# A change to a kernel

A Trainium2 kernel in Tile. Each change is traced through the code before it is run; then its result is given, and at the end why.

## The inputs

From the reference program:

~~~python
D_MODEL = 1024
BATCH = 1
SEQ = 512
DEPTH = 2
N_MEM = 256
NORM_EPS = 1e-6
NEG_INF = -1e30
ATTN_BLOCK = 128
LRU_WIDTH = 1024
LRU_BLOCKS = 16
LRU_BLOCK_DIM = LRU_WIDTH // LRU_BLOCKS
CONV_WIDTH = 4
LRU_C = 8.0
LRU_A_MIN = 0.9
LRU_A_MAX = 0.999
DIL_GROUPS = ((128, 1), (512, 4), (2048, 16))
DIL_HEADS = 4
DIL_HEAD_DIM = 128
DIL_WIDTH = DIL_HEADS * DIL_HEAD_DIM
DIL_QKV = len(DIL_GROUPS) * DIL_WIDTH
MEM_HEADS = 4
MEM_HEAD_DIM = 64
MEM_WIDTH = MEM_HEADS * MEM_HEAD_DIM
NSA_HEADS = 16
NSA_KV_GROUPS = 2
NSA_HEADS_PER_GROUP = NSA_HEADS // NSA_KV_GROUPS
NSA_HEAD_DIM = 64
NSA_WIDTH = NSA_HEADS * NSA_HEAD_DIM
NSA_KV = NSA_KV_GROUPS * NSA_HEAD_DIM
CMP_BLOCK = 32
CMP_STRIDE = 16
SLC_BLOCK = 64
SLC_TOP_N = 8
WIN_SIZE = 512
PHI_HIDDEN = 256
SEL_FORCE = 1e6
N_EVEN = (DEPTH + 1) // 2
N_ODD = DEPTH // 2
HAWK_IN_SPLITS = (LRU_WIDTH, LRU_WIDTH, DIL_QKV, DIL_QKV, DIL_QKV, DIL_WIDTH, MEM_WIDTH, MEM_WIDTH)
HAWK_IN = sum(HAWK_IN_SPLITS)
MEM_LEN = 256
def setup_inputs(seed=0):
    out = dict(first_inputs(seed))
    for name, value in second_inputs(seed + 1).items():
        if name != "x":
            out[name + "_2"] = value
    return out
def setup_inputs(seed=0):
    import zlib
    import numpy as np
    out = dict(_drawn_inputs(seed))
    spreads = {}
    factors = {'hawk_norm': 5.693,
     'hawk_gate_a_b': 8.0,
     'hawk_gate_x_b': 8.0,
     'hawk_mem_norm': 8.0,
     'nsa_norm': 7.273,
     'nsa_pe_k': 8.0,
     'nsa_pe_v': 2.949,
     'nsa_mem_norm': 8.0,
     'mem_2': 3.609,
     'lambda_q1_2': 4.649,
     'lambda_k1_2': 4.924,
     'lambda_q2_2': 8.0,
     'lambda_k2_2': 6.804,
     'diff_subln_g_2': 38.924,
     'w_mem_kv_2': 3.529,
     'w_br_mem_2': 3.528,
     'router_bias_2': 6.895}
    for name, (base, spread) in spreads.items():
        noise = np.random.default_rng([zlib.crc32(name.encode()), seed]).standard_normal(out[name].shape)
        drawn = base * np.exp(spread * noise) if base else spread * noise
        out[name] = __import__('jax').numpy.asarray(drawn.astype(out[name].dtype))
    for name, factor in factors.items():
        out[name] = (out[name] * factor).astype(out[name].dtype)
    return out
~~~

## The kernel

This version passes the check below. Parts that the changes do not touch are left out, as marked.

~~~python
import math
from contextlib import ExitStack, contextmanager
import concourse.bass as bass
import concourse.tile as tile
from concourse import mybir
from concourse.masks import make_identity
F32 = mybir.dt.float32
F32R = mybir.dt.float32r
BF16 = mybir.dt.bfloat16
I32 = mybir.dt.int32
AF = mybir.ActivationFunctionType
OP = mybir.AluOpType
AX = mybir.AxisListType
PSUM = bass.MemoryType.PSUM
DRAM = bass.MemoryType.DRAM
P = 128
T = 512
D = 1024
# ... lines 19 to 26 left out
    0.0007498941849917173, 0.000562341301701963, 0.0004216965171508491, 0.0003162277571391314,
    0.00023713737027719617, 0.00017782794020604342, 0.0001333521504420787]
ALPHA = 4.0 ** 0.25
N_OV = 7
# ... lines 31 to 37 stand in the diff
    def __init__(self, tc, I, es):
        self.tc, self.nc, self.I = tc, tc.nc, I
        pool = lambda name, bufs=1, **kw: es.enter_context(tc.tile_pool(name=name, bufs=bufs, **kw))
        self.cp = pool("const")
        self.wp = pool("work")
# ... lines 43 to 46 left out
    def phase(self, name, t2, e=0, r=0, pj=3, ps=2, pt=2, po=1):
        old = getattr(self, "ph", None), getattr(self, "pp", None), getattr(self, "bufs", None)
        self.bufs = {"t2": t2, "e": e, "r": r, "pj": pj, "ps": ps, "pt": pt, "po": po}
        with self.tc.tile_pool(name=name, bufs=1) as self.ph:
            with self.tc.tile_pool(name=name + "p", bufs=1, space=PSUM) as self.pp:
                yield
        self.ph, self.pp, self.bufs = old
    def t2(self, dt=F32, name="t"):
        return self.ph.tile([P, 512], dt, name=name, tag="t2", bufs=self.bufs["t2"])
    def rt(self, name="r", dt=F32):
        return self.ph.tile([P, 512], dt, name=name, tag="r", bufs=self.bufs["r"])
    def et(self, name="e"):
        return self.ph.tile([P, 1280], F32, name=name, tag="e", bufs=self.bufs["e"])
    def xt(self):
        t = self.wp.tile([P, 2, 512], F32R, name="x", tag="xt", bufs=8)
        return t[:, 0], t[:, 1]
    def x2(self):
        return [self.t2(F32, "x") for _ in range(2)]
    def small(self, shape, dt=F32, name="s", bufs=3):
        return self.ph.tile([P] + list(shape), dt, name=name, tag=name, bufs=bufs)
    def pj(self, name="pj"):
        return self.pp.tile([P, 512], F32, name=name, tag="pj", bufs=self.bufs["pj"])
    def ps(self, name="ps"):
        return self.pp.tile([P, 512], F32, name=name, tag="ps", bufs=self.bufs["ps"])
    def pt(self, name="pt"):
        return self.pp.tile([P, 512], F32, name=name, tag="pt", bufs=self.bufs["pt"])
    def po(self, name="po"):
        return self.pp.tile([P, 512], F32, name=name, tag="po", bufs=self.bufs["po"])
    def hi(self, out, src, scale=1.0, bias=None):
        if bias is not None or not isinstance(scale, float):
            self.nc.scalar.activation(out, src, AF.Identity, bias=0.0 if bias is None else bias, scale=scale)
        elif scale == 1.0:
            self.nc.scalar.copy(out, src)
        else:
            self.nc.scalar.activation(out, src, AF.Copy, scale=scale)
    def lo(self, out, src, h, scale=1.0):
        if isinstance(scale, float) and scale == 1.0:
            self.nc.vector.tensor_tensor(out, src, h.bitcast(F32), op=OP.subtract)
        else:
            self.nc.vector.scalar_tensor_tensor(out, src, scale, h.bitcast(F32), op0=OP.mult, op1=OP.subtract)
    def split(self, src, scale=1.0, name="y"):
        h, l = self.t2(F32R, name + "h"), self.t2(F32R, name + "l")
        n = src.shape[-1]
        self.hi(h[:, :n], src, scale)
        self.lo(l[:, :n], src, h[:, :n], scale)
        return h, l
    def chunk(self, pieces, kt=4):
        raw = self.wp.tile([P, 4, 256], F32, name="wr", tag="wr", bufs=4)
        wh = self.wp.tile([P, 4, 256], F32R, name="wh", tag="wh", bufs=3)
        wl = self.wp.tile([P, 4, 256], F32R, name="wl", tag="wl", bufs=3)
        c = 0
        for ap in pieces:
            n = ap.shape[1]
# ... lines 100 to 102 left out
        ins = self.nc.vector.tensor_tensor(wl[:, :kt, :c], raw[:, :kt, :c], wh[:, :kt, :c].bitcast(F32), op=OP.subtract)
        if self.later:
            with self.tc.issue_after(ins.ins):
# ... lines 106 to 118 left out
        mm(ps, a[0], b[0], start=first, stop=False)
        mm(ps, a[0], b[1], start=False, stop=False)
        mm(ps, a[1], b[0], start=False, stop=last)
    def fm(self, w, x, n=512, cols=2):
        for j in range(cols):
# ... lines 124 to 127 left out
            yield ps
    def tm(self, w, x, tok, ps):
        n = ps.shape[-1]
        for k in range(len(w)):
            self.mm3(ps, [tok(v) for v in x[k]], [v[:, :n] for v in w[k]], k == 0, k == len(w) - 1)
    def rsqrt(self, y, v, n):
        nc = self.nc
        t = self.small([16], name="rs")[:, :n]
        nc.vector.tensor_scalar(t.bitcast(I32), v.bitcast(I32), 1, None, op0=OP.logical_shift_right)
        nc.vector.tensor_scalar(y.bitcast(I32), t.bitcast(I32), -1.0, float(0x5F3759DF), op0=OP.mult, op1=OP.add)
        for _ in range(3):
# ... lines 139 to 145 left out
    def rms(self, x, eps=1e-6):
        nc = self.nc
        s = self.small([5], name="rms")
# ... lines 149 to 151 left out
        nc.vector.tensor_scalar(s[:, 2:3], s[:, 2:3], 1.0 / D, eps, op0=OP.mult, op1=OP.add)
# ... lines 153 to 155 left out
    def transpose_split(self, xs, g=None, pair=None, b=None):
        nc = self.nc
        pair = pair or self.xt
        out = []
        n = P * len(xs)
        for k in range(8):
            ps = self.pt()
            for i, x in enumerate(xs):
                nc.tensor.transpose(ps[:, i * P:(i + 1) * P], x[k // 4][:, k % 4 * P:(k % 4 + 1) * P], self.ident)
            h, l = pair()
            self.hi(h[:, :n], ps[:, :n], 1.0 if g is None else g[:, k:k + 1], None if b is None else b[:, k:k + 1])
            if b is None:
                self.lo(l[:, :n], ps[:, :n], h[:, :n], 1.0 if g is None else g[:, k:k + 1])
            else:
                t = self.t2(F32, "xb")
                nc.vector.tensor_scalar(t, ps, g[:, k:k + 1], b[:, k:k + 1], op0=OP.mult, op1=OP.add)
                self.lo(l[:, :n], t, h[:, :n])
            out.append((h[:, :n], l[:, :n]))
        return out
    def load_x(self, src, i):
        x = self.x2()
        for h in range(2):
            self.nc.sync.dma_start(x[h], src[i * P:(i + 1) * P, h * 512:(h + 1) * 512])
        return x
    def constants(self):
        nc, I, cp = self.nc, self.I, self.cp
        self.ident = cp.tile([P, P], F32, name="ident")
# ... lines 183 to 189 left out
        self.vec = {}
        for r in rows:
            src = self.ph.tile([P, P], F32, name=f"vrow{len(self.vec)}")
# ... lines 193 to 206 left out
    def distances(self, causal):
# ... lines 208 to 213 left out
        nc.gpsimd.affine_select(t, t, pattern=[[-1, 896]], compare_op=OP.is_ge, fill=BIG if causal else 1e3 * BIG,
                                base=384, channel_multiplier=1)
        return t
    def mk(self, name="mk", dt=F32):
        return self.wp.tile([P, 512], dt, name=name, tag="mk", bufs=6)
    def mem_kv(self, name, W, hd, gain):
        nc = self.nc
        xs = []
        for i in range(2):
            m = self.load_x(self.I[name][0], i)
            if gain is not None:
                self.rms(m)
            xs.append(m)
        def pair():
            t = self.t2(F32R, "mx")
            return t[:, :256], t[:, 256:]
        x = self.transpose_split(xs, gain, pair)
        kw = 4 * hd
        khs, kls = [], []
        for c in range(0, kw, 256):
            w = self.wcols(W, c)
            h, l = self.mk("mkh", F32R), self.mk("mkl", F32R)
            h, l = [h[:, :256], h[:, 256:]], [l[:, :256], l[:, 256:]]
            for j, ps in enumerate(self.fm(w, x, n=256)):
                if hd == 128:
                    self.hi(h[j], ps[:, :256])
                    self.lo(l[j], ps[:, :256], h[j])
                else:
                    if j:
                        h, l = self.mk("mkh", F32R), self.mk("mkl", F32R)
                        h, l = [h[:, :256], h[:, 256:]], [l[:, :256], l[:, 256:]]
                    self.dup(ps[:, :256], h, l)
                    khs += h
                    kls += l
            if hd == 128:
                khs += h
                kls += l
        vs = [self.mk("mv") for _ in range(2)]
        for c in range(0, kw, 256):
            w = self.wcols(W, kw + c)
            ps = self.pj()
            for i in range(2):
                self.tm(w, x, lambda v: v[:, i * P:(i + 1) * P], ps[:, i * 256:(i + 1) * 256])
            for i in range(2):
                nc.scalar.copy(vs[i][:, c:c + 256], ps[:, i * 256:(i + 1) * 256])
        return khs, kls, vs
    def dup(self, ps, hs, ls):
        for a in range(2):
            src = ps[a * 64:(a + 1) * 64]
# ... lines 263 to 266 left out
    def qstack(self, ps, scale, n=512):
        out = []
        for a in range(2):
            q = self.t2(F32R, "q2")
            src = ps[a * 64:(a + 1) * 64, :n]
# ... lines 272 to 290 left out
        nc.scalar.activation(e, e, AF.Exp, scale=-1.0, bias=m, accum_out=l)
    def mem_attn(self, q, kv, hd, h, po, half):
# ... lines 293 to 296 left out
        for i in range(0, 4, 2):
# ... lines 298 to 302 left out
            for a in range(2):
                nc.scalar.activation(e[:, (i + a) * 256:(i + a + 1) * 256], ps[:, a * 256:(a + 1) * 256], AF.Exp,
                                     bias=s[:, i + a:i + a + 1], accum_out=s[:, 4 + i + a:5 + i + a])
# ... lines 306 to 319 left out
    def silu2(self, ps, n=512):
        nc = self.nc
        t = self.t2(F32, "sz")[:, :n]
        nc.scalar.activation(t, ps, AF.Tanh, scale=0.5)
        nc.vector.scalar_tensor_tensor(t, t, 1.0, ps, op0=OP.add, op1=OP.mult)
# ... lines 325 to 336 left out
    def hawk(self, x):
        nc, I = self.nc, self.I
        W = I["hawk_w_in"][0]
        cp = self.ph
        dx = cp.tile([P, 384], F32, name="dx")
        nc.gpsimd.iota(dx, pattern=[[-1, 384]], base=128, channel_multiplier=1, allow_small_or_imprecise_dtypes=True)
        for base, cm, pat in ((128, 1, -1), (0, -1, 1)):
            nc.gpsimd.affine_select(dx, dx, pattern=[[pat, 384]], compare_op=OP.is_ge, fill=1e3 * BIG, base=base,
                                    channel_multiplier=cm)
        d1 = cp.tile([P, P], F32, name="d1")
        nc.gpsimd.iota(d1, pattern=[[-4, P]], base=0, channel_multiplier=4, allow_small_or_imprecise_dtypes=True)
        nc.gpsimd.affine_select(d1, d1, pattern=[[-1, P]], compare_op=OP.is_ge, fill=1e3 * BIG, base=0,
                                channel_multiplier=1)
        dm = cp.tile([P, P], I32, name="dm")
        nc.gpsimd.iota(dm, pattern=[[1, P]], base=128, channel_multiplier=-1)
# ... lines 352 to 362 left out
        kv = self.mem_kv("mem", I["hawk_w_mem_kv"][0], 64, self.vec["hawk_mem_norm", 0])
        yb += self.mem_branch(x, W, 7168, kv, 64, 0.125)
        xs = [self.load_x(I["x"][0], i) for i in range(4)]
# ... lines 366 to 368 left out
        for name in ("hawk_gate_a_w", "hawk_gate_x_w"):
            t = self.et("gw")[:, :D].rearrange("p (c j) -> p c j", c=8)
            nc.gpsimd.memset(t, 0.0)
            src = I[name][0].rearrange("(c b) i j -> b i c j", b=2)
# ... lines 373 to 379 left out
        for c4 in range(0, 8, 2):
            at, xi = [], []
            v4 = [self.rt("v") for _ in range(2)]
# ... lines 383 to 427 left out
    def dilated(self, W, x, sp, sl, nscale, dx, d1, d2):
        nc = self.nc
        st = [self.small([4, 2, 2], name=f"st{g}") for g in range(3)]
# ... lines 431 to 485 left out
        for order in range(2):
            a = self.small([4, 3, 2, 2], name="wa")
            src = sd.rearrange("(i p) g c -> p i (g c)", p=P) if order == 0 else sd.rearrange("(p f) g c -> p f (g c)", f=4)
# ... lines 489 to 518 left out
        for a in range(2):
# ... lines 520 to 533 left out
            po = self.po()
# ... lines 535 to 547 left out
    def mem_branch(self, x, W, c0, kv, hd, scale):
        nc = self.nc
        qs = []
        for ps in self.fm(self.wcols(W, c0), x):
# ... lines 552 to 554 left out
        for a in range(2):
            po = self.po()
# ... lines 557 to 562 left out
    def compress(self, psk, psv, cd):
        nc, I = self.nc, self.I
        X = []
        for name, ps in (("nsa_pe_k", psk), ("nsa_pe_v", psv)):
            xt = self.et("cx")[:, :D].rearrange("p (m g n) -> p m g n", m=16, g=2)
            nc.vector.memset(xt[:, :, :, 31:32], 0.0)
            pe = self.vec[name, 0]
            for g in range(2):
                for l in range(2):
                    src = bass.AP(tensor=ps.tensor, offset=ps[g * 64:(g + 1) * 64, l:l + 1].offset,
# ... lines 573 to 576 left out
        ph = self.pj()
# ... lines 578 to 589 left out
        pt = self.pt()
# ... lines 591 to 613 left out
    def nsa(self, x, src, kv):
        nc, I, cp = self.nc, self.I, self.ph
        W = I["nsa_w_in"][0]
        pd = self.distances(False)
        cd = cp.tile([P, 4, 32], F32, name="cd")
        nc.gpsimd.iota(cd, pattern=[[P, 4], [-16, 32]], base=-31, channel_multiplier=1, allow_small_or_imprecise_dtypes=True)
        nc.gpsimd.affine_select(cd, cd, pattern=[[P, 4], [-16, 32]], compare_op=OP.is_ge, fill=1e3 * BIG, base=-31,
                                channel_multiplier=1)
# ... lines 622 to 631 left out
        for b, ps in enumerate(self.fm(w, x)):
# ... lines 633 to 645 left out
        ps = next(self.fm(self.wcols(W, 1792, 128), x, cols=1))
        gl = self.t2(F32, "gl")
        nc.vector.tensor_copy(gl[:48], ps[:48])
        pt = self.pt()
# ... lines 650 to 660 left out
        for c in range(4):
# ... lines 662 to 666 left out
            for a in range(4):
                if a % 2 == 0:
                    sc = self.t2(F32, "sc")
# ... lines 670 to 675 left out
                st = self.small([2, 2, 4], name="nst")
                es = [self.et("ne") for _ in range(2)]
                for i in range(4):
# ... lines 679 to 681 left out
                    lo = 32 if i == 3 else 0
# ... lines 683 to 704 left out
                if a % 2 == 0:
                    po = self.po()
# ... lines 707 to 747 left out
        xs = [self.load_x(src, i) for i in range(4)]
        self.out_proj(y, I["nsa_w_out"][0], 0, xs)
        return xs
    def rope_tables(self):
        nc, cp = self.nc, self.cp
        p = self.ph
        pos = p.tile([P, 4], I32, name="pos")
# ... lines 755 to 790 left out
        nc.vector.tensor_reduce(ls, lp, axis=AX.X, op=OP.add)
# ... lines 792 to 797 left out
    def rope(self, ps, ip, outs):
        nc = self.nc
        i0 = 2 * ip
# ... lines 801 to 815 left out
    def diff_proj(self, x, W, c, out):
# ... lines 817 to 845 left out
        for ip in range(2):
# ... lines 847 to 859 left out
            yield
    def diff_head(self, l, b, qkv, gs, ya):
# ... lines 862 to 864 left out
        st = self.small([2, 2, 4], name="dst")
        es = [self.et("be") for _ in range(2)]
        for i in range(4):
            n = (i + 1) * P
            m = max(256, n)
            for u in range(2):
# ... lines 871 to 873 left out
                self.softmax_neg(es[u][:, off[i]:off[i] + n], ps[:, :n], self.cm[:, 384 - i * P:384 - i * P + n],
                                 st[:, 0, u, i:i + 1], st[:, 1, u, i:i + 1])
        nc.vector.reciprocal(st[:, 1], st[:, 1])
        nc.vector.tensor_scalar(st[:, 1, 1], st[:, 1, 1], self.nlam[:, l:l + 1], None, op0=OP.mult)
        for i in range(4):
            o = slice(off[i], off[i] + (i + 1) * P)
            nc.vector.tensor_scalar(es[1][:, o], es[1][:, o], st[:, 1, 1, i:i + 1], None, op0=OP.mult)
            nc.vector.scalar_tensor_tensor(es[0][:, o], es[0][:, o], st[:, 1, 0, i:i + 1], es[1][:, o],
                                           op0=OP.mult, op1=OP.add)
        yield
        pts = {}
        for grp in ((0,), (1, 3), (2,)):
# ... lines 886 to 888 left out
            for j in grp:
                for i in range(j, 4):
                    nc.tensor.transpose(pt[:, o:o + P], es[0][:, off[i] + j * P:off[i] + (j + 1) * P], self.ident)
# ... lines 892 to 894 left out
        po = self.po()
        for i in range(4):
            for j in range(i + 1):
                nc.tensor.matmul(po[:, i * P:(i + 1) * P], pts[j, i], vt[j // 2][:, j % 2, b * P:(b + 1) * P],
                                 start=j == 0, stop=j == i)
        ss = self.small([2, 4], name="ss")
        on = self.t2(F32, "on")
        for i in range(4):
            nc.scalar.activation(on[:, i * P:(i + 1) * P], po[:, i * P:(i + 1) * P], AF.Square,
# ... lines 904 to 906 left out
        for i in range(4):
            nc.vector.tensor_scalar(on[:, i * P:(i + 1) * P], po[:, i * P:(i + 1) * P], ss[:, 1, i:i + 1], None,
                                    op0=OP.mult)
        yield
        pt = self.pt()
        for i in range(4):
            nc.tensor.transpose(pt[:, i * P:(i + 1) * P], on[:, i * P:(i + 1) * P], self.ident)
        t = self.t2(F32, "yt")
        self.hi(t, pt, gs)
        ya.append(t)
    def diff_attn(self, l, x, W, fill):
        gs = self.small([1], name="gs", bufs=1)
        self.nc.vector.tensor_scalar(gs, self.vec["diff_subln_g_2", 0][:, l:l + 1], 1.0 - self.lam_init[l], None, op0=OP.mult)
        ya, qkv = [], []
        for _ in self.diff_proj(x, W, 0, qkv):
            pass
        for c in range(4):
            side = self.diff_proj(x, W, c + 1, qkv) if c < 3 else fill
            heads = [self.diff_head(l, b, qkv[c], gs, ya) for b in range(2)]
            for step in ORDER:
                if step < 2:
                    next(heads[step], None)
                else:
                    next(side, None)
        return ya
    def conv_branch(self, l, x, W):
        nc = self.nc
        cw = self.vec["conv_w_2", 0][:, l * 12:(l + 1) * 12]
        y = []
        for c in range(2):
            us = []
            for ps in self.fm(self.wcols(W, 4096 + c * 256), x):
                u = self.t2(F32, "cu")
                nc.scalar.copy(u, ps)
                us.append(u)
            vs = []
            for j, ps in enumerate(self.fm(self.wcols(W, 3584 + c * 256), x)):
# ... lines 944 to 952 left out
                vs.append(v)
            for j, ps in enumerate(self.fm(self.wcols(W, 3072 + c * 256), x)):
                nc.vector.tensor_tensor(vs[j], vs[j], ps, op=OP.mult)
                y.append(self.split(vs[j]))
        return y
    def mem_branch2(self, kv, x, W):
        y = []
        for c in range(2):
            qs = [self.split(ps, float(128 ** -0.5), "q") for ps in self.fm(self.wcols(W, 4608 + c * 256), x)]
            for a in range(2):
                po = self.po()
                self.mem_attn(qs[a], kv, 128, 2 * c + a, po, 0)
                y.append(self.split(po))
        return y
    def gated(self, y, wb, gates, m):
        nc = self.nc
        for c in range(4):
            ts = gates(c)
            for j, ps in enumerate(self.fm(self.wcols(wb, c * 256, kt=len(y)), y)):
                t = ts[j]
                nc.vector.scalar_tensor_tensor(t, t, 1.0, ps, op0=OP.add, op1=OP.mult)
                if len(m) <= 2 * c + j:
                    m.append(t)
                else:
                    nc.vector.tensor_tensor(m[2 * c + j], m[2 * c + j], t, op=OP.add)
    def gates(self, b, c, x, W, ts):
        for ps in self.fm(self.wcols(W, 5120 + b * D + c * 256), x):
            t = self.t2(F32, "gt")
            self.nc.scalar.activation(t, ps, AF.Tanh, scale=0.5)
            ts.append(t)
            yield ts
    def gate_fill(self, x, W, ts):
        for c in range(4):
            yield from self.gates(0, c, x, W, ts)
    def ln_stats(self, r):
        nc = self.nc
        s = self.small([20], name="ln")
        for h in range(2):
            nc.vector.bn_stats(s[:, h * 6:(h + 1) * 6], r[h])
        nc.vector.bn_aggr(s[:, 12:14], s[:, 0:12].rearrange("p (h c) -> p h c", h=2))
        nc.vector.tensor_scalar(s[:, 14:15], s[:, 13:14], 1e-5, None, op0=OP.add)
# ... lines 994 to 1002 stand in the diff
            add.tensor_tensor(out[h], out[h], gb[1][h], op=OP.add)
    def bcast(self, ap, l=0):
        ts = []
        for h in range(2):
            t = self.t2(F32, "bc")
            self.nc.sync.dma_start(t, bass.AP(tensor=ap.tensor, offset=ap.offset + l * D + h * 512, ap=[[0, P], [1, 512]]))
            ts.append(t)
        return ts
    def block(self, l, x, src, kv, finish):
        nc, I = self.nc, self.I
        W = I["w_in_2"][l]
        halves = lambda t: [t[:, :512], t[:, 512:]]
        vec = lambda name: self.vec[name, 0][:, l * 8:(l + 1) * 8]
        with self.phase(f"mix{l}", t2=T2[2], e=4):
# ... lines 1017 to 1020 left out
            for _ in fill:
                pass
# ... lines 1023 to 1025 left out
            self.gated(ya, I["w_br_attn_2"][l], lambda c: ts[2 * c:2 * c + 2], m)
            self.gated(yc, I["w_br_conv_2"][l], lambda c: list(self.gates(1, c, x, W, []))[-1], m)
            ym = self.mem_branch2(kv, x, W)
            self.gated(ym, I["w_br_mem_2"][l], lambda c: list(self.gates(2, c, x, W, []))[-1], m)
# ... lines 1030 to 1066 stand in the diff
        nc.gpsimd.iota(self.rev, pattern=[[-1, 16]], base=16, channel_multiplier=0, allow_small_or_imprecise_dtypes=True)
# ... lines 1068 to 1074 stand in the diff
        nc.gpsimd.memset(self.ones, 1.0)
        self.tri = cp.tile([P, P], BF16, name="tri")
        nc.gpsimd.affine_select(self.tri, self.ones, pattern=[[1, P]], compare_op=OP.is_gt, fill=0.0, base=0,
                                channel_multiplier=-1)
# ... lines 1079 to 1086 left out
        self.yd = self.dp.tile([SLOTS, D], F32, name="yd")
    def clear_slots(self):
        nc = self.nc
        z = self.rt("zero")
        nc.gpsimd.memset(z, 0.0)
# ... lines 1092 to 1105 stand in the diff
        for k in range(0, 8, 2):
            pt = self.pt()
            for u in range(2):
                for a in range(2):
                    f = (k + u) % 4 * P
                    nc.tensor.transpose(pt[:, (2 * u + a) * P:(2 * u + a + 1) * P], n[a][(k + u) // 4][:, f:f + P], self.ident)
            t = self.t2(F32, "xr")
            for u in range(2):
                if u:
                    nc.scalar.activation(t[:, 256:], pt[:, 256:], AF.Identity, scale=g[:, k + 1:k + 2], bias=b[:, k + 1:k + 2])
                else:
                    nc.vector.tensor_scalar(t[:, :256], pt[:, :256], g[:, k:k + 1], b[:, k:k + 1], op0=OP.mult, op1=OP.add)
            xr.append(t)
        for a in range(2):
            for k in range(8):
                o = k % 2 * 256 + a * P
                nc.tensor.matmul(pl[:, (i0 + a) * 16:(i0 + a + 1) * 16], xr[k // 2][:, o:o + P], self.wrt[:, k],
# ... lines 1123 to 1159 stand in the diff
        nc.tensor.matmul(pp[:, :64], self.tri, sel.rearrange("p i e -> p (i e)"), start=True, stop=False)
# ... lines 1161 to 1171 stand in the diff
            nc.vector.tensor_scalar(inc, cnt[:, 0], lim, None, op0=OP.is_gt)
            tt(nov, nov, inc, op=OP.add)
        nc.vector.tensor_tensor_scan(out=inc, data0=self.one16, data1=nov, initial=0.0, op0=OP.mult, op1=OP.add)
# ... lines 1175 to 1191 stand in the diff
            nc.vector.tensor_copy(slot[:, :, j], slotf[:, j])
        eb = self.small([N_OV, 16], name="reb", bufs=1)
        tt(eb, inc[:, None, :].to_broadcast([P, N_OV, 16]), self.ov[:, :, None].to_broadcast([P, N_OV, 16]), op=OP.is_le)
        ebf = self.small([8], name="rebf", bufs=1)
# ... lines 1196 to 1202 stand in the diff
        out = []
        for k in range(0, kt, 2):
            self.n += 1
            if self.n % 5 in (0, 2):
                raw = self.wp.tile([P, 2, 512], F32, name="wr", tag="wr", bufs=4)
            else:
                raw = self.ph.tile([P, 2, 512], F32, name="mr", tag="mr", bufs=RAW[0])
            if self.n % 2:
                wh = self.wp.tile([P, 2, 512], F32R, name="wh", tag="wh", bufs=3)
                wl = self.wp.tile([P, 2, 512], F32R, name="wl", tag="wl", bufs=3)
            else:
                wh = self.ph.tile([P, 2, 512], F32R, name="mh", tag="mh", bufs=RAW[1])
                wl = self.ph.tile([P, 2, 512], F32R, name="ml", tag="ml", bufs=RAW[1])
            self.nc.sync.dma_start(raw, ap[k * P:(k + 2) * P].rearrange("(k p) c -> p k c", p=P))
            self.nc.scalar.copy(wh, raw)
            self.nc.vector.tensor_tensor(wl, raw, wh.bitcast(F32), op=OP.subtract)
# ... lines 1219 to 1225 stand in the diff
        for k in range(0, 8, 2):
            pt = self.pt()
            for u in range(2):
                f = slice((k + u) * P, (k + u + 1) * P)
                for i in range(4):
                    for part in range(2):
                        nc.tensor.matmul(pt[:, u * n:(u + 1) * n], xs[i][part][:, f], oh[:, i], start=i == 0 and part == 0,
                                         stop=i == 3 and part == 1)
# ... lines 1234 to 1244 stand in the diff
        pg, pu = self.pj(), self.pj()
        whole = lambda v: v
        self.tm(self.wrows(wg, 8), xT, whole, pg)
        hs = self.t2(F32, "hs")
        nc.scalar.activation(hs, pg, AF.Silu)
        self.tm(self.wrows(wu, 8), xT, whole, pu)
# ... lines 1251 to 1257 stand in the diff
        nc = self.nc
        for c in range(2):
            py = self.pj()
            self.tm(self.wrows(wd[:, c * 512:(c + 1) * 512], 4), hT, lambda v: v, py)
# ... lines 1262 to 1277 stand in the diff
                self.expert_down(hT, W[2][e - 1], self.yd[(e - 1) * P:e * P])
            hT = h2
            if e % 2:
                xT = nx
# ... lines 1282 to 1292 stand in the diff
                ev = nc.values_load(ovi[0:1, bass.ds(b, 1)], engines=[mybir.EngineType.SP], min_val=0, max_val=15)
                row = b * P + 16 * P
                we = [w[bass.ds(ev, 1)].rearrange("o k c -> (o k) c") for w in W]
                oh = self.f4(F32R, "oh").rearrange("p (i a s) -> p i a s", i=4, a=2)
                for i in range(4):
                    nc.vector.tensor_scalar(oh[:, i, 1], cur, slotf[:, 0, i:i + 1], None, op0=OP.is_equal)
                    nc.vector.scalar_tensor_tensor(oh[:, i, 0], cur, slotf[:, 1, i:i + 1], oh[:, i, 1].bitcast(F32),
                                                   op0=OP.is_equal, op1=OP.add)
                nc.vector.tensor_scalar(cur, cur, float(P), None, op0=OP.add)
# ... lines 1302 to 1320 stand in the diff
        s = self.ph.tile([P, 5, 8], F32, name="sp")
        a, z, z2, acc, out = [s[:, i] for i in range(5)]
        nc.scalar.activation(a, lam, AF.Abs)
        nc.scalar.activation(a, a, AF.Exp, scale=-1.0)
        nc.vector.tensor_scalar(z, a, 2.0, None, op0=OP.add)
        nc.vector.reciprocal(z, z)
# ... lines 1327 to 1337 left out
def body(tc, I, out, stop=None):
    with ExitStack() as es:
# ... lines 1340 to 1345 left out
        mid = [k.dp.tile([T, D], F32, name=f"mid{i}") for i in range(3)]
# ... lines 1347 to 1350 left out
        kv1 = lambda: k.mem_kv("mem", I["nsa_w_mem_kv"][0], 64, k.vec["nsa_mem_norm", 0])
        kv2 = lambda: k.mem_kv("mem_2", I["w_mem_kv_2"][0], 128, None)
        src = mid[0]
        if stop and stop.endswith("1"):
            src = I["hawk_out"][0]
            with k.phase("pre", t2=40, e=2, r=2):
                if stop == "first1":
                    k.clear_slots()
                xs = [k.load_x(src, i) for i in range(4)]
# ... lines 1360 to 1362 left out
                x = k.transpose_split(xs, k.vec["nsa_norm", 0] if stop == "nsa1" else None)
                kv = kv1() if stop == "nsa1" else kv2()
        else:
            with k.phase("hawk", t2=T2[0], e=4, r=11):
                xs = [k.load_x(I["x"][0], i) for i in range(4)]
                for t in xs:
                    k.rms(t)
                x = k.transpose_split(xs, k.vec["hawk_norm", 0])
# ... lines 1371 to 1377 left out
                x = k.transpose_split(xs, k.vec["nsa_norm", 0])
                kv = kv1()
        if stop == "first1":
            src1 = src
        else:
            with k.phase("nsa", t2=T2[1], e=5, r=6):
                xs = k.nsa(x, src, kv)
# ... lines 1385 to 1389 left out
                x = k.transpose_split(xs, k.vec["final_norm", 0])
                kv = kv2()
                g = k.bcast(I["final_norm"])
                for t in xs:
                    for h in range(2):
                        nc.vector.tensor_tensor(t[h], t[h], g[h], op=OP.mult)
# ... lines 1396 to 1401 stand in the diff
            store(mid[2], n)
# ... lines 1403 to 1409 stand in the diff
            if stop == "ln1":
                return
            src1 = mid[2]
def kernel(**inputs):
# ... lines 1414 to 1417 left out
    arrays, I = {}, {}
    for name, v in inputs.items():
        a = np.ascontiguousarray(v)
        arrays["in_" + name] = a
        I[name] = nc.dram_tensor("in_" + name, a.shape, mybir.dt.from_np(a.dtype), kind="ExternalInput").ap()
    out = nc.dram_tensor("out_0", (1, T, D), F32, kind="ExternalOutput").ap()
# ... lines 1424 to 1427 left out
~~~

## The check

Each version is built for the chip and then run in the instruction-level simulator with its race detector on. The run must end, and the outputs must be finite and agree with the reference within bounds. A version can fail by a data race, a semaphore race, a deadlock, NaN or inf, wrong values, a read of memory that it has not written, or a refusal by the build. The simulator fills memory that was never written with NaN and refuses most reads of bytes that still belong to an earlier tile. Tile gives a tile its slot at its first write; tiles of one tag take their slots in the order in which the code first writes them, while other ready work may be reordered; a deadlock over slots is found when the kernel is built.

## Change 1, to the kernel above

~~~diff
--- before.py
+++ after.py
@@ -31,7 +31,7 @@
 RAW = 6, 2
 ORDER = (0, 2, 1, 2, 0, 2, 2, 1, 2, 0, 2, 1)
 SLOTS = (16 + N_OV) * P
-T2 = (29, 27, 45, 22)
+T2 = (29, 27, 45, 26)
 def slopes(n):
     return [float(2.0 ** (-8.0 * (i + 1) / n)) for i in range(n)]
 class K:
@@ -994,9 +994,12 @@
         self.rsqrt(s[:, 15:16], s[:, 14:15], 1)
         nc.vector.scalar_tensor_tensor(s[:, 16:17], s[:, 12:13], -1.0, s[:, 15:16], op0=OP.mult, op1=OP.mult)
         return s[:, 12:13], s[:, 15:16], s[:, 16:17]
-    def normal(self, r, st):
+    def normal(self, r, st, vector=0):
         for h in range(2):
-            self.nc.scalar.activation(r[h], r[h], AF.Identity, scale=st[1], bias=st[2])
+            if vector:
+                self.nc.vector.tensor_scalar(r[h], r[h], st[0], st[1], op0=OP.subtract, op1=OP.mult)
+            else:
+                self.nc.scalar.activation(r[h], r[h], AF.Identity, scale=st[1], bias=st[2])
     def affine(self, out, n, gb, mul, add):
         for h in range(2):
             mul.tensor_tensor(out[h], n[h], gb[0][h], op=OP.mult)
@@ -1030,37 +1033,48 @@
             mg = [self.split(t, 0.5) for t in m]
             gb = [self.bcast(I["ln1_g_2"], l), self.bcast(I["ln1_b_2"], l)]
             wo = I["w_out_2"][l]
-            x1 = []
+            xs = [self.load_x(src, i) for i in range(4)]
+            x1 = [None] * 4
             pl = self.ps()
+            side = iter(())
             for i in range(0, 4, 2):
-                xs = [self.load_x(src, i + a) for a in range(2)]
                 for c in range(0, D, 256):
                     w = self.wcols(wo, c)
                     ps = self.pj()
                     for a in range(2):
                         self.tm(w, mg, lambda v: v[:, (i + a) * P:(i + a + 1) * P], ps[:, a * 256:(a + 1) * 256])
                     for a in range(2):
-                        t = xs[a][c // 512][:, c % 512:c % 512 + 256]
+                        t = xs[i + a][c // 512][:, c % 512:c % 512 + 256]
                         nc.vector.scalar_tensor_tensor(t, t, ALPHA, ps[:, a * 256:(a + 1) * 256], op0=OP.mult, op1=OP.add)
-                for a in range(2):
-                    self.normal(xs[a], self.ln_stats(xs[a]))
-                self.logits(xs, vec("ln1_g_2"), vec("ln1_b_2"), pl, i)
-                for a in range(2):
-                    x1.append(self.wp.tile([P, D], F32, name="x1", tag="xt", bufs=8))
-                    self.affine(halves(x1[-1]), xs[a], gb, nc.gpsimd, nc.gpsimd if i else nc.vector)
+                    next(side, None)
+                side = self.after_mix(l, xs, i, gb, pl, x1)
+            for _ in side:
+                pass
             rt = self.route(pl)
+            kv = self.mem_kv("mem_2", I["w_mem_kv_2"][l + 1], 128, None) if l == 0 else None
         with self.phase(f"moe{l}", t2=T2[3], pj=5, ps=0, pt=3, po=0):
-            xs = []
-            for i in range(4):
-                h, lo = self.wp.tile([P, D], F32R, name="x1h", tag="xt", bufs=8), self.f4(F32R, "x1l")
-                self.hi(h, x1[i])
-                self.lo(lo, x1[i], h)
-                xs.append((h, lo))
-            f, kv = self.moe(l, x1, xs, rt)
             gb = [self.bcast(I["ln2_g_2"], l), self.bcast(I["ln2_b_2"], l)]
-            for i in range(4):
-                self.normal(f[i], self.ln_stats(f[i]))
+            f = self.moe(l, x1, rt)
             return finish(f, gb, vec("ln2_g_2"), vec("ln2_b_2")), kv
+    def after_mix(self, l, xs, i0, gb, pl, x1):
+        nc = self.nc
+        vec = lambda name: self.vec[name, 0][:, l * 8:(l + 1) * 8]
+        st = [self.ln_stats(xs[i0 + a]) for a in range(2)]
+        yield
+        for a in range(2):
+            self.normal(xs[i0 + a], st[a], a)
+        yield
+        self.logits(xs[i0:i0 + 2], vec("ln1_g_2"), vec("ln1_b_2"), pl, i0)
+        yield
+        for a in range(2):
+            t = self.x2()
+            self.affine(t, xs[i0 + a], gb, nc.gpsimd, nc.gpsimd)
+            h, lo = [self.wp.tile([P, D], F32R, name="x1", tag="xt", bufs=8) for _ in range(2)]
+            for u in range(2):
+                o = slice(u * 512, (u + 1) * 512)
+                self.hi(h[:, o], t[u])
+                self.lo(lo[:, o], t[u], h[:, o])
+            x1[i0 + a] = h, lo
     def moe_constants(self):
         nc, cp = self.nc, self.cp
         self.rev = cp.tile([P, 16], F32, name="rev")
@@ -1068,7 +1082,7 @@
         self.e128 = cp.tile([P, 16], F32, name="e128")
         nc.gpsimd.iota(self.e128, pattern=[[P, 16]], base=0, channel_multiplier=0, allow_small_or_imprecise_dtypes=True)
         self.iota = cp.tile([P, P], F32, name="iota")
-        nc.gpsimd.iota(self.iota, pattern=[[1, P]], base=0, channel_multiplier=0, allow_small_or_imprecise_dtypes=True)
+        nc.gpsimd.iota(self.iota, pattern=[[1, P]], base=1, channel_multiplier=0, allow_small_or_imprecise_dtypes=True)
         self.ov = cp.tile([P, N_OV], F32, name="ov")
         nc.gpsimd.iota(self.ov, pattern=[[1, N_OV]], base=0, channel_multiplier=0, allow_small_or_imprecise_dtypes=True)
         self.ones = cp.tile([P, P], BF16, name="ones")
@@ -1092,14 +1106,15 @@
         blocks = [self.yd[i * P:(i + 1) * P] for i in range(16, 16 + N_OV)]
         self.later = [lambda d=d: nc.gpsimd.dma_start(d.rearrange("p (h c) -> p h c", h=2),
                                                       z[:, None, :].to_broadcast([P, 2, 512])) for d in blocks]
-    def first_max(self, v, oh, t, mx, n, k):
-        nc = self.nc
+    def first_max(self, v, oh, t, mx):
+        nc = self.nc
+        bc = lambda u: u[:, :, None].to_broadcast([P, 4, 16])
         nc.vector.tensor_reduce(mx, v, axis=AX.X, op=OP.max)
-        nc.vector.tensor_tensor(t, v, mx[:, :, None].to_broadcast([P, n, k]), op=OP.is_equal)
-        nc.vector.tensor_tensor(t, t, self.rev[:, None, :k].to_broadcast([P, n, k]), op=OP.mult)
-        m2 = self.small([4], name="fm2")[:, :n]
+        nc.vector.tensor_tensor(t, v, bc(mx), op=OP.is_equal)
+        nc.vector.tensor_tensor(t, t, self.rev[:, None, :].to_broadcast([P, 4, 16]), op=OP.mult)
+        m2 = self.small([4], name="fm2")
         nc.vector.tensor_reduce(m2, t, axis=AX.X, op=OP.max)
-        nc.vector.tensor_tensor(oh, t, m2[:, :, None].to_broadcast([P, n, k]), op=OP.is_equal)
+        nc.vector.tensor_tensor(oh, t, bc(m2), op=OP.is_equal)
     def logits(self, n, g, b, pl, i0):
         nc = self.nc
         xr = []
@@ -1123,37 +1138,22 @@
                                  start=k == 0, stop=k == 7)
     def route(self, pl):
         nc = self.nc
-        S = [self.small([4, 16], name=f"rt{j}", bufs=1) for j in range(7)]
-        sc, a, b, oh1, oh2, sm, pos = S
-        q = self.small([10, 4], name="rq", bufs=1)
+        tt = nc.vector.tensor_tensor
+        keep = lambda shape, dt, name: self.wp.tile([P] + shape, dt, name=name, tag=name, bufs=1)
+        sc, a, oh1, oh2, sm = [self.small([4, 16], name=f"rt{j}", bufs=1) for j in range(5)]
+        q = self.small([4, 4], name="rq", bufs=1)
         bc = lambda v: v[:, :, None].to_broadcast([P, 4, 16])
-        tt = nc.vector.tensor_tensor
+        v4 = lambda t: t.rearrange("p i (g e) -> p i g e", g=4)
         tt(sc, pl[:, :64].rearrange("p (i e) -> p i e", i=4), self.rb[:, None, :].to_broadcast([P, 4, 16]), op=OP.add)
-        nc.vector.tensor_reduce(q[:, 0], sc, axis=AX.X, op=OP.max)
+        self.first_max(sc, oh1, a, q[:, 0])
         tt(sc, sc, bc(q[:, 0]), op=OP.subtract)
         nc.scalar.activation(sc, sc, AF.Exp)
-        nc.vector.tensor_reduce(q[:, 1], sc, axis=AX.X, op=OP.add)
-        nc.vector.reciprocal(q[:, 1], q[:, 1])
-        tt(sc, sc, bc(q[:, 1]), op=OP.mult)
-        gm = self.small([3, 4, 4], name="rg", bufs=1)
-        nc.vector.tensor_reduce(gm[:, 0], sc.rearrange("p i (g e) -> p i g e", g=4), axis=AX.X, op=OP.max)
-        self.first_max(gm[:, 0], gm[:, 1], gm[:, 2], q[:, 2], 4, 4)
-        ge = gm[:, 1, :, :, None].to_broadcast([P, 4, 4, 4])
-        v4 = lambda t: t.rearrange("p i (g e) -> p i g e", g=4)
-        nc.vector.tensor_scalar(sm, sc, 1.0, None, op0=OP.add)
-        tt(v4(sm), v4(sm), ge, op=OP.mult)
-        nc.vector.tensor_scalar(sm, sm, -1.0, None, op0=OP.add)
-        self.first_max(sm, oh1, a, q[:, 3], 4, 16)
+        gm = self.small([4, 4], name="rg", bufs=1)
+        nc.vector.tensor_reduce(gm, v4(oh1), axis=AX.X, op=OP.max)
+        nc.vector.scalar_tensor_tensor(v4(sm), v4(sc), 1.0, gm[:, :, :, None].to_broadcast([P, 4, 4, 4]), op0=OP.add,
+                                       op1=OP.mult)
         nc.vector.scalar_tensor_tensor(sm, oh1, -4.0, sm, op0=OP.mult, op1=OP.add)
-        self.first_max(sm, oh2, a, q[:, 4], 4, 16)
-        wv = self.wp.tile([P, 2, 4], F32, name="rw", tag="rw", bufs=1)
-        for j, oh in enumerate((oh1, oh2)):
-            tt(a, oh, sc, op=OP.mult)
-            nc.vector.tensor_reduce(wv[:, j], a, axis=AX.X, op=OP.add)
-        tt(q[:, 5], wv[:, 0], wv[:, 1], op=OP.add)
-        nc.vector.reciprocal(q[:, 5], q[:, 5])
-        for j in range(2):
-            tt(wv[:, j], wv[:, j], q[:, 5], op=OP.mult)
+        self.first_max(sm, oh2, a, q[:, 1])
         sel = self.small([4, 16], BF16, name="rsel", bufs=1)
         tt(sel, oh1, oh2, op=OP.add)
         pp = self.ps()
@@ -1161,11 +1161,22 @@
         for i in range(3):
             for j in range(i + 1, 4):
                 nc.tensor.matmul(pp[:, j * 16:(j + 1) * 16], self.ones, sel[:, i], start=False, stop=i == 2)
-        pc = self.ps()
+        rank = keep([4, 16], F32, "rank")
+        p4 = pp[:, :64].rearrange("p (i e) -> p i e", i=4)
+        nc.vector.scalar_tensor_tensor(rank, p4, 1.0, sel, op0=OP.add, op1=OP.mult)
+        pos = self.small([4, 16], name="rpos", bufs=1)
+        nc.vector.tensor_copy(pos, p4)
+        pc = self.po()
         for i in range(4):
             nc.tensor.matmul(pc[:, :16], self.ones, sel[:, i], start=i == 0, stop=i == 3)
-        cnt = self.small([6, 16], name="rc", bufs=1)
+        cnt = self.small([4, 16], name="rc", bufs=1)
         nc.vector.tensor_copy(cnt[:, 0], pc[:, :16])
+        wv = keep([2, 4], F32, "rw")
+        tt(a, oh2, sc, op=OP.mult)
+        nc.vector.tensor_reduce(wv[:, 1], a, axis=AX.X, op=OP.add)
+        nc.vector.tensor_scalar(wv[:, 0], wv[:, 1], 1.0, None, op0=OP.add)
+        nc.vector.reciprocal(wv[:, 0], wv[:, 0])
+        tt(wv[:, 1], wv[:, 1], wv[:, 0], op=OP.mult)
         nov, inc, bse = cnt[:, 1], cnt[:, 2], cnt[:, 3]
         nc.vector.tensor_scalar(nov, cnt[:, 0], 128.5, None, op0=OP.is_gt)
         for lim in (256.5, 384.5):
@@ -1175,17 +1186,11 @@
         tt(bse, inc, nov, op=OP.subtract)
         nc.vector.tensor_scalar(bse, bse, 128.0, 15.0 * 128.0, op0=OP.mult, op1=OP.add)
         tt(bse, bse, self.e128, op=OP.subtract)
-        nc.vector.tensor_copy(pos, pp[:, :64].rearrange("p (i e) -> p i e", i=4))
-        rank = self.wp.tile([P, 4, 16], F32, name="rank", tag="rank", bufs=1)
-        tt(sm, oh1, oh2, op=OP.add)
-        nc.vector.scalar_tensor_tensor(rank, pos, 1.0, sm, op0=OP.add, op1=OP.mult)
-        nc.vector.tensor_scalar(rank, rank, -1.0, None, op0=OP.add)
         nc.vector.tensor_scalar(a, pos, 127.5, None, op0=OP.is_gt)
         tt(a, a, bse[:, None, :].to_broadcast([P, 4, 16]), op=OP.mult)
         tt(pos, pos, a, op=OP.add)
         tt(pos, pos, self.e128[:, None, :].to_broadcast([P, 4, 16]), op=OP.add)
-        slot = self.wp.tile([P, 4, 2], I32, name="rslot", tag="rslot", bufs=1)
-        slotf = self.wp.tile([P, 2, 4], F32, name="rslotf", tag="rslotf", bufs=1)
+        slot, slotf = keep([4, 2], I32, "rslot"), keep([2, 4], F32, "rslotf")
         for j, oh in enumerate((oh1, oh2)):
             tt(a, oh, pos, op=OP.mult)
             nc.vector.tensor_reduce(slotf[:, j], a, axis=AX.X, op=OP.add)
@@ -1196,7 +1201,7 @@
         nc.vector.tensor_reduce(ebf[:, :N_OV], eb, axis=AX.X, op=OP.add)
         nc.vector.tensor_scalar(ebf[:, :N_OV], ebf[:, :N_OV], 15.0, None, op0=OP.min)
         nc.vector.tensor_copy(ebf[:, 7:8], inc[:, 15:16])
-        ovi = self.wp.tile([P, 8], I32, name="rovi", tag="rovi", bufs=1)
+        ovi = keep([8], I32, "rovi")
         nc.vector.tensor_copy(ovi, ebf)
         return slot, slotf, rank, wv, ovi
     def wrows(self, ap, kt):
@@ -1219,7 +1224,7 @@
             out += [(wh[:, i], wl[:, i]) for i in range(2)]
         return out
     def f4(self, dt=F32R, name="f4"):
-        return self.ph.tile([P, D], dt, name=name, tag="f4", bufs=8)
+        return self.ph.tile([P, D], dt, name=name, tag="f4", bufs=6)
     def expert_in(self, xs, oh, n):
         nc = self.nc
         xT = []
@@ -1234,11 +1239,11 @@
             h, lo = self.split(pt[:, :2 * n], 1.0, "xg")
             xT += [(h[:, u * n:(u + 1) * n], lo[:, u * n:(u + 1) * n]) for u in range(2)]
         return xT
-    def expert_slots(self, rank, e):
+    def expert_slots(self, rank, e, eng):
         oh = self.f4(F32R, "oh").rearrange("p (i a s) -> p i a s", i=4, a=2)
         for a in range(2):
             for i in range(4):
-                self.nc.gpsimd.tensor_scalar(oh[:, i, a], self.iota, rank[:, i, e + a:e + a + 1], None, op0=OP.is_equal)
+                eng.tensor_scalar(oh[:, i, a], self.iota, rank[:, i, e + a:e + a + 1], None, op0=OP.is_equal)
         return oh.rearrange("p i a s -> p i (a s)")
     def expert_up(self, xT, wg, wu):
         nc = self.nc
@@ -1251,7 +1256,7 @@
         nc.vector.tensor_tensor(hs, hs, pu, op=OP.mult)
         pt = self.pt()
         for k in range(4):
-            nc.tensor.transpose(pt[:, k * P:(k + 1) * P], hs[:, k * P:(k + 1) * P], self.ident)
+            self.last_pe = nc.tensor.transpose(pt[:, k * P:(k + 1) * P], hs[:, k * P:(k + 1) * P], self.ident)
         h, lo = self.split(pt, 1.0, "h")
         return [(h[:, k * P:(k + 1) * P], lo[:, k * P:(k + 1) * P]) for k in range(4)]
     def expert_down(self, hT, wd, yrow):
@@ -1262,16 +1267,15 @@
             yo = self.t2(F32, "yo")
             nc.scalar.copy(yo, py)
             nc.scalar.dma_start(yrow[:, c * 512:(c + 1) * 512], yo)
-    def moe(self, l, x1, xs, rt):
+    def moe(self, l, xs, rt):
         nc, I, tc = self.nc, self.I, self.tc
         slot, slotf, rank, wv, ovi = rt
-        kv = self.mem_kv("mem_2", I["w_mem_kv_2"][l + 1], 128, None) if l == 0 else None
         W = [I[n][l] for n in ("w_exp_gate_2", "w_exp_up_2", "w_exp_down_2")]
-        xT = self.expert_in(xs, self.expert_slots(rank, 0), 256)
+        xT = self.expert_in(xs, self.expert_slots(rank, 0, nc.vector), 256)
         hT = None
         for e in range(16):
             if e % 2 == 0:
-                nx = self.expert_in(xs, self.expert_slots(rank, e + 2), 256) if e < 14 else None
+                nx = self.expert_in(xs, self.expert_slots(rank, e + 2, nc.gpsimd), 256) if e < 14 else None
             o = e % 2 * P
             h2 = self.expert_up([[v[:, o:o + P] for v in t] for t in xT], W[0][e], W[1][e])
             if e:
@@ -1282,11 +1286,14 @@
         self.expert_down(hT, W[2][15], self.yd[15 * P:16 * P])
         f = []
         for i in range(4):
-            f.append(self.x2())
-            for h in range(2):
-                nc.scalar.activation(f[i][h], x1[i][:, h * 512:(h + 1) * 512], AF.Copy, scale=ALPHA)
+            with tc.issue_after(self.last_pe.ins):
+                f.append(self.x2())
+                for h in range(2):
+                    o = slice(h * 512, (h + 1) * 512)
+                    nc.gpsimd.tensor_tensor(f[i][h], xs[i][0][:, o].bitcast(F32), xs[i][1][:, o].bitcast(F32), op=OP.add)
+                    nc.scalar.activation(f[i][h], f[i][h], AF.Copy, scale=ALPHA)
         cur = self.small([P], name="cur", bufs=1)
-        nc.vector.tensor_scalar(cur, self.iota, 16.0 * P, None, op0=OP.add)
+        nc.vector.tensor_scalar(cur, self.iota, 16.0 * P - 1.0, None, op0=OP.add)
         nov = nc.values_load(ovi[0:1, 7:8], min_val=0, max_val=N_OV)
         with tc.If(nov > 0):
             with tc.For_i(0, nov, 1) as b:
@@ -1302,19 +1309,19 @@
                 xT = self.expert_in(xs, oh.rearrange("p i a s -> p i (a s)"), 256)
                 xT = [[v[:, :P] for v in t] for t in xT]
                 self.expert_down(self.expert_up(xT, we[0], we[1]), we[2], self.yd[bass.ds(row, P)])
+        gs = []
         for i in range(4):
-            gs = []
             for j in range(2):
                 g = self.f4(F32, "yg")
                 nc.gpsimd.indirect_dma_start(out=g, out_offset=None, in_=self.yd,
                                              in_offset=bass.IndirectOffsetOnAxis(ap=slot[:, i, j:j + 1], axis=0))
                 gs.append(g)
-            for h in range(2):
-                o = slice(h * 512, (h + 1) * 512)
-                nc.scalar.activation(gs[0][:, o], gs[0][:, o], AF.Copy, scale=wv[:, 0, i:i + 1])
-                nc.gpsimd.tensor_tensor(f[i][h], f[i][h], gs[0][:, o], op=OP.add)
-                nc.vector.scalar_tensor_tensor(f[i][h], gs[1][:, o], wv[:, 1, i:i + 1], f[i][h], op0=OP.mult, op1=OP.add)
-        return f, kv
+        for i in range(4):
+            for j in range(2):
+                for h in range(2):
+                    nc.vector.scalar_tensor_tensor(f[i][h], gs[2 * i + j][:, h * 512:(h + 1) * 512], wv[:, j, i:i + 1],
+                                                   f[i][h], op0=OP.mult, op1=OP.add)
+        return f
     def softplus_neg(self):
         nc = self.nc
         lam = self.vec["hawk_lambda", 0]
@@ -1396,6 +1403,8 @@
                 store(mid[1], xs)
                 src1 = mid[1]
         def between(n, gb, g, b):
+            for t in n:
+                k.normal(t, k.ln_stats(t))
             x = k.transpose_split(n, g, None, b)
             for t in n:
                 k.affine(t, t, gb, nc.gpsimd, nc.gpsimd)
@@ -1403,7 +1412,14 @@
             return x
         def final(n, gb, g, b):
             for i, t in enumerate(n):
-                k.affine(t, t, gb, nc.vector, nc.gpsimd)
+                st = k.ln_stats(t)
+                if i < 3:
+                    k.normal(t, st)
+                    k.affine(t, t, gb, nc.vector, nc.gpsimd)
+                else:
+                    for h in range(2):
+                        nc.vector.scalar_tensor_tensor(t[h], t[h], st[0], gb[0][h], op0=OP.subtract, op1=OP.mult)
+                        nc.vector.scalar_tensor_tensor(t[h], t[h], st[1], gb[1][h], op0=OP.mult, op1=OP.add)
             store(out[0], n)
         for l in range(2):
             x, kv = k.block(l, x, src1, kv, final if l or stop == "ln1" else between)
~~~

### Trace

1. Hunks in order.
- `T2[3]` goes from 22 to 26 (tag `t2`, moe phases).
- `normal` gains a Vector form.
- `block` loads all `xs` early, drives `after_mix` as a generator, and moves `mem_kv` into the mix phase and `gb` ahead of `moe`.
- `after_mix` writes hi/lo pairs straight into tag `xt`.
- `iota` gets base 1.
- `first_max` loses `n, k`.
- `route` is rewritten, with `pc` on `po` and `keep` tiles in `wp`.
- `f4` drops from 8 to 6 bufs.
- `expert_slots` takes an engine, and `last_pe` is recorded.
- `moe` rebuilds `f` from hi + lo, shifts `cur`, and issues eight gathers before any combine.
- `between` and `final` take over the normalization.

2. The generator. With i=0, `side = iter(())`, so four `next(side, None)` calls do nothing; then `side = after_mix(..., 0, ...)`. With i=2, c=0 runs the stats, c=256 the normalization, c=512 the logits, and c=768 the affine and split, ending at StopIteration. The second generator is drained by `for _ in side`. `x1[0..3]` are all set before `moe`, and `pl` has all 64 columns before `route`. Each logits group runs k=0..7 without another group between in `pl`, so a later `start` clears bits only of finished sums.

3. `normal` with vector=1 computes (r − `st[0]`)·`st[1]`, where `ln_stats` returns mean, rstd and −mean·rstd. This equals the Scalar form. Tag `ln` has 3 bufs, and two are live per generator. Closed.

4. Does tag `xt` (8) overflow? `x` from `transpose_split` holds 8. Its last printed reads are the gates and `mem_branch2`, ahead of the output projection. `after_mix` writes 4 + 4 = 8 tiles, read until the overflow loop. `between` then writes 8 more, after those reads. No tile waits on a later tile of the tag.

5. Mix-phase `t2` (45). Near the projection: `m` 8, `mg` 16, `gb` 4, `xs` 8 = 36. With `m` released, 28 plus `xr` 4 plus `t` 2 = 34. `mem_kv` then adds at most 4 loads and 8 `mx`, and `mg` can retire by then. Tag `mk` has 6 bufs: hd=128 needs two h/l pairs and two `vs`, exactly 6, and the old six were last read by `mem_branch2`. PSUM: `mem_kv` draws on `pt` and `pj`, both present (2 and 3). `ps` (2) carries `pl` and `pp`; `pc` takes the single `po`, free after `mem_branch2`. Banks: 3+2+2+1 = 8.

6. `route` arithmetic. `first_max` now runs on biased logits, with `rev` 16..1, so the first maximal expert gives `oh1`. After subtraction and Exp the winner has 1.0. `gm` marks its group. `sm` is (sc+1)·gm: at least 1 in the group, 0 outside, and 2−4 = −2 at the winner; the second `first_max` therefore stays in the group. Before, the same order stood with −1 offsets. Weights: 1/(1+s2) and s2/(1+s2), equal to p1/(p1+p2). `q` uses rows 0 and 1 of 4, and `cnt` rows 0..3 of 4. `b` and `gm[:, 2]` have no remaining printed reader.

7. New operands there. `scalar_tensor_tensor(rank, p4, 1.0, sel, ...)` has one PSUM input and one bf16 SBUF input on Vector. The Trainium skill's PSUM page allows one PSUM tensor input per Vector instruction, and here there is exactly one. `v4(sm)` with a broadcast `gm` is written with three free dims, the same shapes that the removed `tensor_tensor` took. Legality for this exact form is not stated by the skill, so a small residue stays.

8. Rank shift. Selected: pos+1 in 1..; unselected: 0. `iota` is 1..128, so unselected matches nothing and pos 0..127 match. `cur` = iota + 2048 − 1 = 2048.., as before; `slotf` holds pos-based slots, unshifted. Values agree.

9. Moe `t2` (26). `gb` 4 is live throughout. At e=2: `gb` 4, `xT` 8, `nx` 8, `hT` 2 = 22; `hs` 23; `h2` 25; `hs` retires on its transposes; two `yo` reach 26. Overflow loop: `gb` 4, `f` 8, `xT` 8, `hs` 1, h/lo 2, `yo` 2 = 25. It fits. Space: +4·2048 bytes for `t2`, −2·4096 bytes for `f4`: zero net. Mix smalls shrink.

10. `f4` with 6 bufs and eight `yg`. Does gather 7 wait for ever? Its slot comes from `gs[0]`, whose readers are the two Vector instructions on `f[0][0]` and `f[0][1]`. These need only gather 1, `wv` and `f[0]`, all traced before. They lie later in the code, but on another engine, and need no later `f4` tile, so as ready work they can be placed ahead of the blocked gather. Gather 8 follows likewise from `gs[1]`. The Pool queue behind gather 7 holds nothing those readers need: `f[0]`'s Pool add was issued earlier, before the overflow loop. No cycle.

11. `f` rebuild. `issue_after(self.last_pe.ins)` ties only instructions on TensorE; the block issues Pool and Scalar work, so the edge may be empty, and data does not depend on it. hi + lo restores x1, then Copy scales by ALPHA in place. Both Pool inputs are SBUF. `xs` is also read by the loop, but nothing overwrites it.

12. `between` normalizes before `transpose_split`. `final` for i=3: (t−mean)·g, then ·rstd + b, the same value. `oh` through Vector into F32R already exists in the loop code. DMA gathers read `self.yd` under tracked dependencies as before.

13. Weighing: no data error, uninitialized read or slot cycle was found. The riskiest new access is gather 7 against six `f4` slots, closed by the combine reading `gs[0]`, `wv` and `f[0]` alone. The forecast is a pass, with residue on the slot scheduling and on the three-dim `scalar_tensor_tensor`.

Verdict before the run: it passes the check (chance of passing: 80 in 100).

### Result

The version passed the check.

## Why change 1 passed

A near version deadlocked:

~~~text
DeadlockException: Deadlock detected!
Tile xgh_18903 (needed by I-18853, BassTileConditionalBlock from kernel.py::1298) is waiting for a slot of tag 't2' of pool 'moe0' (bufs=22); only 12 of that tag's slots are held (by bc_15085, bc_15087, bc_15089, bc_15091, x_18813, x_18814, x_18819, x_18820, x_18825, x_18826, x_18831, x_18832), but this control-flow block can't start until as many are free as its body uses.
If the tiles on a line above must be live at the same time, raise bufs= for their tag or give some of them another tag.
  line 1440, in kernel: with tile.TileContext(nc) as tc:
~~~

From that version to this one:

~~~diff
--- before.py
+++ after.py
@@ -32,5 +32,5 @@
 ORDER = (0, 2, 1, 2, 0, 2, 2, 1, 2, 0, 2, 1)
 SLOTS = (16 + N_OV) * P
-T2 = (29, 27, 45, 22)
+T2 = (29, 27, 45, 26)
 def slopes(n):
     return [float(2.0 ** (-8.0 * (i + 1) / n)) for i in range(n)]
@@ -1052,7 +1052,8 @@
                 pass
             rt = self.route(pl)
+            kv = self.mem_kv("mem_2", I["w_mem_kv_2"][l + 1], 128, None) if l == 0 else None
         with self.phase(f"moe{l}", t2=T2[3], pj=5, ps=0, pt=3, po=0):
             gb = [self.bcast(I["ln2_g_2"], l), self.bcast(I["ln2_b_2"], l)]
-            f, kv = self.moe(l, x1, rt)
+            f = self.moe(l, x1, rt)
             return finish(f, gb, vec("ln2_g_2"), vec("ln2_b_2")), kv
     def after_mix(self, l, xs, i0, gb, pl, x1):
@@ -1224,5 +1225,5 @@
         return out
     def f4(self, dt=F32R, name="f4"):
-        return self.ph.tile([P, D], dt, name=name, tag="f4", bufs=8)
+        return self.ph.tile([P, D], dt, name=name, tag="f4", bufs=6)
     def expert_in(self, xs, oh, n):
         nc = self.nc
@@ -1270,5 +1271,4 @@
         nc, I, tc = self.nc, self.I, self.tc
         slot, slotf, rank, wv, ovi = rt
-        kv = self.mem_kv("mem_2", I["w_mem_kv_2"][l + 1], 128, None) if l == 0 else None
         W = [I[n][l] for n in ("w_exp_gate_2", "w_exp_up_2", "w_exp_down_2")]
         xT = self.expert_in(xs, self.expert_slots(rank, 0, nc.vector), 256)
@@ -1322,5 +1322,5 @@
                     nc.vector.scalar_tensor_tensor(f[i][h], gs[2 * i + j][:, h * 512:(h + 1) * 512], wv[:, j, i:i + 1],
                                                    f[i][h], op0=OP.mult, op1=OP.add)
-        return f, kv
+        return f
     def softplus_neg(self):
         nc = self.nc
~~~

The place where the near version failed is tag `t2` in the moe phase, at the overflow block under `tc.If(nov > 0)`. Change 1 moves the two `ln2` `bcast` calls ahead of `self.moe`, so four `bc` tiles are held there, besides the eight `x` tiles of `f`.

The near version's message lists exactly these 12 held tiles out of bufs=22, leaving 10. It also states the deciding rule: the control-flow block cannot start until as many slots are free as its body uses.

By code, that body first-writes 13 `t2` tiles: eight from the four `split` calls of `expert_in`, one `hs`, two from the split of `h`, and two `yo`. With `T2 = (29, 27, 45, 26)`, 14 are free, so 12 + 13 = 25 fits. The kernel before change 1 fetched `gb` after `moe`: 8 + 13 = 21 fitted in 22. The message does not print the body's count; the two runs only bound it to between 11 and 14.

The `f4` cut from 8 to 6 gives back 2·4096 bytes, which equals the four added 2048-byte `t2` slots. Its eight gathers still get slots, because the readers of `gs[0]` and `gs[1]` need only `f[0]`, `wv` and gathers already served. The `mem_kv` tiles are not among the held slots in the message.

On a chip. No chip run of this version is shown, and a pass in the simulator leaves that open.

The trace in hindsight. The forecast was right. Step 9 decided it: "gb 4, f 8, xT 8, hs 1, h/lo 2, yo 2 = 25" against 26 is the sum that the near version's message turns on, although the step added the tiles as live together and did not know the rule that the block reserves its slots before it starts. Step 13 named gather 7 as the riskiest access; the near run shows that the overflow block's `t2` slots were at least as tight. The result settles step 10's slot order for eight gathers in six slots and step 7's `scalar_tensor_tensor` with the broadcast `gm`, for the build and simulator only. Steps 4 and 5 rest partly on left-out lines of `block`, `fm` and `wcols`.

To carry over. When tiles are moved to be live across a Tile control-flow block, add those held outside it that its body does not use to the slots (at most `bufs`) that its body uses for each tag, and compare the sum with `bufs`, since by the message the block waits for all of them before it starts.
